# A change to a kernel

A Trainium2 kernel in raw Bass. Each change is traced through the code before it is run; then its result is given, and at the end why.

## The inputs

From the reference program:

~~~python
D_MODEL = 1024
BATCH = 1
SEQ = 1024
DEPTH = 1
D_MIX = D_MODEL
D_CONV = D_MIX // 2
N_CONV_HEADS = 8
CONV_WIDTH = 31
D_POOL = D_MIX - D_CONV
POOL_WINDOWS = (2, 4, 8, 16)
N_POOL_GROUPS = len(POOL_WINDOWS)
POOL_GROUP_DIM = D_POOL // N_POOL_GROUPS
D_IN = 2 * D_CONV + D_POOL
D_FF = 2816
FFN_CONV_WIDTH = 3
EPS = 1e-6
kernel_name = "hybrid_conformer_pool_convffn_block"
_drawn_inputs = setup_inputs
def setup_inputs(seed: int = 0) -> dict:
    key = jax.random.key(seed)
    ks = jax.random.split(key, 17)
    f32 = jnp.float32
    L = DEPTH
    def nrm(k, shape, scale):
        return jax.random.normal(k, shape, f32) * scale
    return {
        "x": jax.random.normal(ks[0], (BATCH, SEQ, D_MODEL), f32),
        "norm_mix_g": 1.0 + nrm(ks[1], (L, D_MODEL), 0.05),
        "w_in": nrm(ks[2], (L, D_MODEL, D_IN), D_MODEL ** -0.5),
        "conv_a_w": nrm(ks[3], (L, CONV_WIDTH, D_CONV), CONV_WIDTH ** -0.5),
        "conv_a_b": nrm(ks[4], (L, D_CONV), 0.02),
        "ln_a_g": 1.0 + nrm(ks[5], (L, D_CONV), 0.05),
        "ln_a_b": nrm(ks[6], (L, D_CONV), 0.02),
        "pool_w": nrm(ks[7], (L, N_POOL_GROUPS, POOL_GROUP_DIM, POOL_GROUP_DIM), POOL_GROUP_DIM ** -0.5),
        "pool_scale": 1.0 + nrm(ks[8], (L, D_POOL), 0.1),
        "w_out": nrm(ks[9], (L, D_MIX, D_MODEL), D_MIX ** -0.5),
        "norm_ffn_g": 1.0 + nrm(ks[10], (L, D_MODEL), 0.05),
        "w_up": nrm(ks[11], (L, D_MODEL, 2 * D_FF), D_MODEL ** -0.5),
        "conv_f_w": nrm(ks[12], (L, FFN_CONV_WIDTH, D_FF), FFN_CONV_WIDTH ** -0.5),
        "conv_f_b": nrm(ks[13], (L, D_FF), 0.02),
        "w_down": nrm(ks[14], (L, D_FF, D_MODEL), D_FF ** -0.5),
        "norm_final_g": 1.0 + nrm(ks[15], (D_MODEL,), 0.05),
    }
def setup_inputs(seed=0):
    import zlib
    import numpy as np
    out = dict(_drawn_inputs(seed))
    spreads = {}
    factors = {'conv_a_b': 3.925, 'ln_a_b': 7.258, 'conv_f_b': 6.64}
    for name, (base, spread) in spreads.items():
        noise = np.random.default_rng([zlib.crc32(name.encode()), seed]).standard_normal(out[name].shape)
        drawn = base * np.exp(spread * noise) if base else spread * noise
        out[name] = __import__('jax').numpy.asarray(drawn.astype(out[name].dtype))
    for name, factor in factors.items():
        out[name] = (out[name] * factor).astype(out[name].dtype)
    return out
~~~

## The kernel

This version passes the check below. Parts that the changes do not touch are left out, as marked.

~~~python
from contextlib import ExitStack
import concourse.bass as bass
from concourse import mybir
P = 128
BANK = 512
F32 = mybir.dt.float32
F32R = mybir.dt.float32r
ALU = mybir.AluOpType
ACT = mybir.ActivationFunctionType
def hybrid_block(nc, x, norm_mix_g, w_in, conv_a_w, conv_a_b, ln_a_g, ln_a_b, pool_w, pool_scale,
                 w_out, norm_ffn_g, w_up, conv_f_w, conv_f_b, w_down, norm_final_g, out):
    _, SEQ, D = x.shape
    DEPTH, TAPS, D_CONV = conv_a_w.shape
    GROUPS, GDIM = pool_w.shape[1:3]
    D_FF = w_down.shape[1]
    FTAPS = conv_f_w.shape[1]
# ... lines 17 to 20 left out
    HALF = SEQ // 2
    HT = TT // 2
    CT = D_CONV // P
# ... lines 24 to 39 left out
    CONV_SLOT = 3
    SLOT, J = {}, {}
# ... lines 42 to 66 left out
    J_IN = [J["in", n] for n in range(2 * CT + GROUPS)]
# ... lines 68 to 116 left out
    IN_COLS = (0, D_CONV, W2, D_CONV + W2, 2 * D_CONV + W2, 2 * D_CONV)
    OUT_ROWS = (0, 2, 6, 4)
    U_OUT = len(IN_COLS)
# ... lines 120 to 124 left out
    with ExitStack() as ctx:
        def sb(name, shape, dt=F32):
            return ctx.enter_context(nc.sbuf_tensor(name, shape, dt))
        def sem(name):
            return ctx.enter_context(nc.semaphore(name))
        ROWS = TAPS + 4
        BIAS, LN_G, LN_B, SCALE = range(TAPS, ROWS)
        HEAD = (TAPS + 1) * CT
        FROWS = (FTAPS + 1) * FT
        REST_ROWS = FROWS + (ROWS - TAPS - 1) * CT
        RING = 8
# ... lines 136 to 142 left out
        with ExitStack() as mixer:
            def early(name, shape, dt=F32):
                return mixer.enter_context(nc.sbuf_tensor(name, shape, dt))
# ... lines 146 to 149 left out
            with nc.sbuf_tensor("pw_hi", [P, GROUPS, P], F32R) as pw_hi:
                with nc.sbuf_tensor("pw_lo", [P, GROUPS, P], F32R) as pw_lo:
                    pass
            gain = early("gain", [P, D])
            prod = early("prod", [P, RING, HALF])
            conv = early("conv", [P, 2, CT, HALF])
            w_hi.append(early("w_hi2", [P, 2 * D], F32R))
            w_lo.append(early("w_lo2", [P, 2 * D], F32R))
            tokens = shared("tokens", [P, GROUPS, SEQ], F32)
            w_hi.append(early("w_hi3", [P, 2 * D], F32R))
            w_lo.append(early("w_lo3", [P, 2 * D], F32R))
            tmp = early("tmp", [P, 2, SEQ])
# ... lines 162 to 181 left out
        s12_hi = sb("s12_hi", [P, 2, HALF], F32R)
        s34_f = shared("s34_f", [P, 2, HALF], F32)
        s34 = sb("s34", [P, 2, HALF], F32R)
        s34_hi = sb("s34_hi", [P, 2, HALF], F32R)
        raw = sb("raw", [P, 2, 2 * D])
        x_sb = sb("x_sb", [P, TT, D])
        ident = sb("ident", [P, P])
        chan_head = sb("chan_head", [P, HEAD])
        chan_rest = sb("chan_rest", [P, REST_ROWS])
        inv_count = sb("inv_count", [P, WINDOWS[-1]])
        edge = sb("edge", [P, WINDOWS[-1]])
        gain_part = sb("gain_part", [P, KT])
        eps = sb("eps", [P, 1])
# ... lines 195 to 200 stand in the diff
        rstd = sb("rstd", [P, 4, TT])
        bn = sb("bn", [P, TT, 6])
        mean_var = sb("mean_var", [P, TT, 2])
        shift = sb("shift", [P, TT])
        head_rows = conv[:, 0, 0, 0:P]
        rest_rows = conv[:, 0, 0, P:2 * P]
        def chan_col(j, r):
            if r <= BIAS:
                return chan_head[:, r * CT + j:r * CT + j + 1]
            at = FROWS + (r - BIAS - 1) * CT + j
            return chan_rest[:, at:at + 1]
        def fchan_col(f, r):
# ... lines 213 to 218 stand in the diff
            return raw[:, 1, SEQ:2 * SEQ] if f == 1 else raw[:, 0, SEQ:2 * SEQ]
        def factor_raw(f, k):
            low, high = slice(0, HALF), slice(HALF, SEQ)
# ... lines 222 to 257 left out
        slot = [ctx.enter_context(nc.psum_tensor(f"slot{s}", [P, 2 * BANK], F32)) for s in range(4)]
        def slot_of(n):
            return slot[SLOT[n]]
# ... lines 261 to 272 left out
        chan_ready = sem("chan_ready")
# ... lines 274 to 287 left out
        u_done = sem("u_done")
        first_tap_done = sem("first_tap_done")
# ... lines 290 to 295 stand in the diff
        row_read = sem("row_read")
        tokens_half_made = sem("tokens_half_made")
# ... lines 298 to 374 left out
        LO_PIECES = [
            ("t1", 1, 0), ("t1", 0, 0), ("t1", 2, 0), ("t1", 3, 0), ("t1", 0, 1), ("t1", 3, 1), ("t1", 1, 1),
            ("t1", 2, 1), ("t1", 4), ("t1", 5), ("t1", 6), ("t1", 7), ("diff", 0), ("ya", 0, 0), ("ya", 0, 1),
            ("diff", 1), ("yb", 0), ("ya", 0, 2), ("ya", 0, 3), ("yb", 1), ("diff", 2), ("diff", 3), ("yb", 2),
            ("yb", 3), ("t2", 0), ("t2", 1), ("ya", 1, 0), ("ya", 1, 1), ("ya", 1, 2), ("ya", 1, 3), ("t2", 2),
# ... lines 380 to 417 stand in the diff
            return max(LO_DONE["t1", m, r] for r in parts) if m < HT else LO_DONE["t1", m]
        read |= {J_T1[m]: (act_lo_done, t1_low(m)) for m in range(TT)}
        for j in range(CT):
            read[J_IN[2 * j]] = (u_done, j + 1)
            read[J_IN[2 * j + 1]] = (sig_done, j + 1)
            read[J_IN[2 * CT + j]] = (tokens_ready, j + 1)
# ... lines 424 to 450 left out
        def _(sp):
            def load_x(m):
                sp.dma_start(x_sb[:, m, :], x_rows[:, m, :]).then_inc(x_loaded[m], 16)
            def load_gain(src):
                sp.dma_start(gain[:, :], src.broadcast_to([P, D])).then_inc(gain_loaded, 16)
            def load_unit(q):
                if q >= 2 + POOL_UNITS:
                    sp.wait_ge(lo_done, 2 * (q - 2 - POOL_UNITS) + 2)
                elif q >= 2:
                    sp.wait_ge(lo_pool_done, half_count(q - 2, 1))
                if q < U_OUT:
                    src = w_in_v[:, :, IN_COLS[q]:IN_COLS[q] + W2]
                else:
                    src = w_out_v[:, OUT_ROWS[q - U_OUT]:OUT_ROWS[q - U_OUT] + 2, :]
                sp.dma_start(whole(raw[:, q % 2, :], q < U_OUT), src).then_inc(raw_loaded[q % 2], 16)
            def load_half(q, t):
                at = IN_COLS[q] + t * P
                sp.dma_start(half_of(raw[:, q, :], True, t), w_in_v[:, :, at:at + P]).then_inc(half_loaded[2 * q + t], 16)
            def load_gate(f):
                if f > 1:
                    sp.wait_ge(block_lo, lo_count(BLOCK["up", 0 if f == 2 else f - 1, T4]))
                src = w_up_v[:, :, f * P:(f + 1) * P]
                sp.dma_start(gate_raw(f).rearrange("p (k n) -> p k n", k=KT), src)\
                  .then_inc(gate1_loaded if f == 1 else gate_loaded, 16)
            def load_value(f, a):
                if f > 1:
                    sp.wait_ge(block_lo, lo_count(BLOCK["up", 0 if f == 2 else f - 1, B22 if a else T3]))
                src = w_up_v[:, a * HT:(a + 1) * HT, D_FF + f * P:D_FF + (f + 1) * P]
# ... lines 479 to 484 left out
            def load_down(i, kk):
# ... lines 486 to 489 left out
                sp.wait_ge(block_lo, lo_count(BLOCK[last_read]))
                sp.dma_start(raw[:, 1, kk * SEQ:(kk + 1) * SEQ], w_down_v[:, 2 * i + kk, :])\
                  .then_inc(down_loaded[kk], 16)
            sp.dma_start(gain_part[:, :], norm_mix_g.rearrange("a (p c) -> (a p) c", p=P)).then_inc(gain_part_loaded, 16)
# ... lines 494 to 503 left out
            def load_rows(dst, at, src):
                rows = src.rearrange("r (c p) -> (r c) p", p=P)
                n = rows.shape[0]
                sp.dma_start(dst[at:at + n, :], rows).then_inc(consts_loaded, 16)
# ... lines 508 to 511 left out
                at = load_rows(rest_rows, at, v)
            sp.dma_start(pw_raw, pool_w_v).then_inc(pool_w_loaded, 16)
# ... lines 514 to 519 stand in the diff
            sp.wait_ge(lo_done, 2 * (U_FFN - POOL_UNITS))
            load_gate(1)
            load_value(1, 0)
            load_value(1, 1)
            for j in range(CT):
                for h in range(2):
                    sp.wait_ge(conv_done[h], JOINED[j, h])
# ... lines 527 to 538 left out
            sp.wait_ge(pe_done, J["up", FT - 1, B22] + 1)
            sp.dma_start(final_gain[:, :], norm_final_g.rearrange("(a d) -> a d", a=1).broadcast_to([P, D]))\
              .then_inc(final_gain_loaded, 16)
            for m in range(TT - 1):
                if m in POOL_TILES:
                    sp.wait_ge(pool_out_ready, POOL_TILES.index(m) + 1)
                else:
                    sp.wait_ge(out_ready, out_count(m))
                sp.dma_start(out_rows[:, m, :], raw[:, m % 4 // 2, (m % 2) * D:(m % 2 + 1) * D])\
                  .then_inc(stored[m % 4], 16)
            for c in range(2):
                sp.wait_ge(out_ready, out_count(TT - 2) + 1 + c)
                sp.dma_start(out_rows[:, TT - 1, c * BANK:(c + 1) * BANK],
                             raw[:, 1, D + c * BANK:D + (c + 1) * BANK]).then_inc(stored[3], 16)
            for b in range(4):
                sp.wait_ge(stored[b], 16 * (3 if b == 3 else 2))
        @block.gpsimd
        def _(pool):
            nc.gpsimd.memset(ident[:, :], 0.0).then_inc(ident_ready, 1)
            pool.wait_ge(ident_ready, 1)
            nc.gpsimd.affine_select(out=ident[:, :], in_=ident[:, :], compare_op=ALU.not_equal, fill=1.0,
                                    base=0, pattern=[[-1, P]], channel_multiplier=1).then_inc(ident_ready, 1)
# ... lines 561 to 566 stand in the diff
                nc.gpsimd.tensor_tensor(half_of(w_lo[s][:, :], True, t), half_of(raw[:, q % 2, :], True, t),
                                        half_of(w_hi[s][:, :].bitcast(F32), True, t),
                                        ALU.subtract).then_inc(lo_pool_done, 1)
            def window(g, b):
# ... lines 571 to 573 left out
                if g == GROUPS - 1:
                    if b == 0:
                        pool.wait_ge(u_done, CT)
                elif b == (g + 1) % 2:
                    pool.wait_ge(d_step, 3 * (GROUPS - 1 - g))
                w, dst = 2 ** b, tmp[:, b % 2, :]
                src = tmp[:, (b + 1) % 2, :] if b else tokens[:, g, :]
                if before + b:
                    pool.wait_ge(window_step, before + 2 * b)
                nc.gpsimd.tensor_tensor(dst[:, w:SEQ], src[:, w:SEQ], src[:, 0:SEQ - w],
                                        ALU.add).then_inc(window_step, 1)
                nc.gpsimd.tensor_copy(dst[:, 0:w], src[:, 0:w]).then_inc(window_step, 1)
            def add(j, h, s):
                n = product_count[j, h, s]
                if s == 1:
                    pool.wait_ge(first_tap_done, first_count[j, h])
# ... lines 590 to 595 stand in the diff
            def adds(j, h, first, end):
                for s in range(first, end):
                    add(j, h, s)
            def pool_w_lo():
                pool.wait_ge(pw_done, 1)
                nc.gpsimd.tensor_tensor(pw_lo[:, :, :], pw_raw, pw_hi[:, :, :].bitcast(F32),
                                        ALU.subtract).then_inc(pw_done, 1)
# ... lines 603 to 608 left out
            def s4_begin(m):
                q, cols, pair = tile_of(m)
                pool.wait_ge(s2_sum, q + 1)
                nc.gpsimd.tensor_tensor(sums_f[:, q, S4, 1], act_hi[:, HT:KT, pair].bitcast(F32),
                                        sums_f[:, q, S2, 1], ALU.subtract).then_inc(s4_part, 1)
# ... lines 614 to 618 left out
            def low(*key):
                n = BLOCK[key]
                pool.wait_ge(block_hi, n + 1)
                nc.gpsimd.tensor_tensor(block_at(n, 1), block_raw(n),
                                        block_at(n, 0).bitcast(F32), ALU.subtract).then_inc(block_lo, 1)
            def factor(f, k):
# ... lines 625 to 641 left out
                nc.gpsimd.tensor_tensor(factor_raw(f, k), factor_raw(f, a), factor_raw(f, b),
                                        ALU.subtract).then_inc(factor_done, 1)
            def part_factors_12(i):
                pool.wait_ge(down_loaded[0], 16 * (i + 1))
                pool.wait_ge(block_lo, lo_count(BLOCK["part", i, 0]))
                nc.gpsimd.tensor_tensor(part_weights(5), down_raw(1), down_raw(0), ALU.subtract).then_inc(part_factor, 1)
# ... lines 648 to 651 left out
                nc.gpsimd.tensor_tensor(part_weights(1), down_raw(3), part_weights(5), ALU.subtract).then_inc(part_factor, 1)
            def part_factors_34(i):
                nc.gpsimd.tensor_tensor(part_weights(2), down_raw(3), down_raw(1), ALU.subtract).then_inc(part_factor, 1)
                pool.wait_ge(block_lo, lo_count(BLOCK["part", i, 1]))
                nc.gpsimd.tensor_tensor(part_weights(3), down_raw(2), part_weights(1), ALU.subtract).then_inc(part_factor, 1)
# ... lines 657 to 661 left out
            pool_w_lo()
            adds(0, 0, 1, 3)
# ... lines 664 to 711 stand in the diff
            window(2, 2)
            add(3, 1, 3)
# ... lines 714 to 723 stand in the diff
            add(2, 1, 5)
            adds(3, 1, 6, 8)
            adds(2, 1, 6, 11)
            add(3, 1, 8)
            add(2, 1, 11)
            adds(3, 1, 9, 12)
            adds(2, 1, 12, 14)
            adds(3, 1, 12, 14)
# ... lines 732 to 809 left out
        def _(act):
            def norm_std(row, m):
# ... lines 812 to 817 left out
                src = slot[down_slot(m)][:, :] if row == FINAL else x_sb[:, m, :]
# ... lines 819 to 828 left out
            def half_hi(q, t):
# ... lines 830 to 841 left out
                nc.scalar.activation(half_of(w_hi[s][:, :], columns, t),
                                     half_of(raw[:, q % 2, :], columns, t), ACT.Copy).then_inc(hi_done, 1)
# ... lines 844 to 849 left out
            def consts_out(b):
                consts = slot_of(J_CONST)
                if b == 0:
                    act.wait_ge(pe_done, J_CONST + 1)
                    nc.scalar.activation(chan_head[:, :], consts[:, 0:HEAD], ACT.Copy).then_inc(chan_ready, 1)
                else:
                    nc.scalar.activation(chan_rest[:, :], consts[:, BANK:BANK + REST_ROWS],
                                         ACT.Copy).then_inc(chan_ready, 1)
            def first_sigmoid():
                act.wait_ge(gate_half_done, 2)
                act.wait_ge(pe_done, J_T1[6] + 1)
                nc.scalar.activation(tmp[:, 0, 0:HALF], slot_of(J_IN[1])[:, 0:HALF], ACT.Sigmoid)\
                  .then_inc(sig_half_done, 1)
            def pool_w_hi():
                act.wait_ge(pool_w_loaded, 16)
                act.wait_ge(normed, TT)
                nc.scalar.activation(pw_hi[:, :, :], pw_raw, ACT.Copy).then_inc(pw_done, 1)
            def gate_sigmoid(j):
                n = J_IN[2 * j + 1]
                act.wait_ge(pe_done, n + 1)
                if j >= 2:
                    act.wait_ge(u_done, j - 1)
                a = HALF if j == 0 else 0
                nc.scalar.activation(tmp[:, j % 2, a:SEQ], slot_of(n)[:, a:SEQ], ACT.Sigmoid).then_inc(sig_done, 1)
# ... lines 874 to 879 stand in the diff
                n = J_IN[2 * CT + 2]
                act.wait_ge(tokens_half_made, 1)
                nc.scalar.activation(tokens[:, 1, 0:HALF], slot_of(n)[:, 0:HALF], ACT.Copy)\
                  .then_inc(tokens_half_read, 1)
            def first_tap(j, h):
                if (j, h) == (0, 0):
                    act.wait_ge(u_half_done, 1)
                else:
                    act.wait_ge(u_done, j + 1)
                if (j, h) == (0, 1):
# ... lines 890 to 895 stand in the diff
            u_seen = set()
            def product(j, h, s):
                n = product_count[j, h, s]
                if n == 1:
                    act.wait_ge(chan_ready, 1)
                if n > RING:
                    act.wait_ge(light_step, add_count[in_order[n - 1 - RING]])
                if (j, h) == (0, 0):
                    act.wait_ge(u_half_done, 1)
# ... lines 905 to 910 stand in the diff
            def products(j, h, first, end):
                for s in range(first, end):
                    product(j, h, s)
# ... lines 914 to 920 left out
            def ln_z(h, i):
# ... lines 922 to 924 left out
                nc.scalar.activation(conv[:, h, i, :], slot_of(J_LN[h][i // 2])[:, bank], ACT.Identity,
                                     bias=shift[:, a + i:a + i + 1],
                                     scale=rstd[:, LN, a + i:a + i + 1]).then_inc(z_done, 1)
            def ln_silu(h, j):
# ... lines 929 to 931 left out
                nc.scalar.activation(y, y, ACT.Silu, scale=chan_col(j, LN_G),
                                     bias=chan_col(j, LN_B)).then_inc(silu_done, 1)
                act.wait_ge(silu_done, h * CT + j + 1)
                nc.scalar.activation(act_hi[:, j, h * HALF:(h + 1) * HALF], y,
                                     ACT.Copy).then_inc(act_hi_done, 1)
            def diff_hi(n):
# ... lines 938 to 940 left out
                else:
                    act.wait_ge(pe_done, J_IN[-1] + 1)
                act.wait_ge(d_step, 3 * (n + 1))
                nc.scalar.activation(act_hi[:, CT + g, :], tokens[:, g, :], ACT.Copy).then_inc(act_hi_done, 1)
            def pool_output(n):
                g = GROUPS - 1 - n
                act.wait_ge(pe_done, J_POOL[n] + 1)
                nc.scalar.activation(act_hi[:, CT + g, :], slot_of(J_POOL[n])[:, :], ACT.Copy,
                                     scale=chan_col(g, SCALE)).then_inc(act_hi_done, 1)
# ... lines 950 to 1013 left out
            def last_tap(f):
# ... lines 1015 to 1020 left out
                nc.scalar.activation(gv_bufs(f)[2], slot[gate_slot(f)][:, :], ACT.Identity,
                                     scale=fchan_col(f, FTAPS - 1), bias=fchan_col(f, FTAPS))\
# ... lines 1023 to 1095 left out
            products(0, 1, 2, 4)
# ... lines 1097 to 1106 left out
            product(0, 1, 12)
            product(0, 1, 11)
# ... lines 1109 to 1148 stand in the diff
            product(3, 0, 1)
            first_tap(3, 0)
            product(3, 0, 3)
            half_hi(5, 1)
            product(3, 0, 4)
# ... lines 1154 to 1165 stand in the diff
            half_hi(6, 1)
            product(3, 0, 8)
# ... lines 1168 to 1184 left out
            ln_silu(0, 1)
            diff_hi(1)
# ... lines 1187 to 1193 stand in the diff
            product(2, 1, 5)
            half_hi(8, 1)
# ... lines 1196 to 1202 stand in the diff
            product(2, 1, 8)
            product(3, 1, 6)
# ... lines 1205 to 1208 left out
            products(2, 1, 6, 8)
# ... lines 1210 to 1213 left out
            products(2, 1, 11, 13)
# ... lines 1215 to 1326 left out
            for m in range(TT - 1):
                act.wait_ge(x2_done, m + 1)
                norm_std(FINAL, m)
                if m in POOL_TILES:
                    act.wait_ge(rstd_done, 2 * TT + m + 1)
                    nc.scalar.activation(x_sb[:, m, :], slot[down_slot(m)][:, :], ACT.Copy,
                                         scale=rstd[:, FINAL, m:m + 1]).then_inc(scaled, 1)
# ... lines 1334 to 1349 left out
        def _(dve):
            def norm_apply(row, m):
# ... lines 1352 to 1363 left out
                if row == FINAL:
                    if m >= 4:
                        dve.wait_ge(stored[m % 4], 16)
                    dst, done = raw[:, m % 4 // 2, (m % 2) * D:(m % 2 + 1) * D], out_ready
                else:
                    dst, done = tmp[:, m % 2, :], normed
                g = final_gain if row == FINAL else gain
                src = slot[down_slot(m)][:, :] if row == FINAL else x_sb[:, m, :]
                nc.vector.scalar_tensor_tensor(dst, src, rstd[:, row, m:m + 1], g[:, :],
                                               ALU.mult, ALU.mult).then_inc(done, 1)
            def gain_out():
                dve.wait_ge(pe_done, J_GAIN + 1)
                nc.vector.tensor_copy(gain[:, :].rearrange("p (q c) -> p c q", c=KT),
                                      slot_of(J_GAIN)[:, :].rearrange("p (c q) -> p c q", c=KT)).then_inc(gain_made, 1)
            def transposed_lo(n, m, count, rows=slice(0, KT)):
                dve.wait_ge(act_hi_done, count)
                cols = slice(m * P, (m + 1) * P)
                nc.vector.tensor_tensor(act_lo[:, rows, cols],
                                        slot_of(n)[:, :].rearrange("p (k n) -> p k n", k=KT)[:, rows, :],
                                        act_hi[:, rows, cols].bitcast(F32), ALU.subtract).then_inc(act_lo_done, 1)
            def unit_lo(q, t):
                s, columns = W_SLOT[q], q < U_OUT
                dve.wait_ge(hi_done, 2 * q + t + 1)
                nc.vector.tensor_tensor(half_of(w_lo[s][:, :], columns, t),
                                        half_of(raw[:, q % 2, :], columns, t),
                                        half_of(w_hi[s][:, :].bitcast(F32), columns, t),
                                        ALU.subtract).then_inc(lo_done, 1)
            def t1_lo(m):
                transposed_lo(J_T1[m], m, HI_DONE["t1", m])
            def t1_half_lo(m, r):
                transposed_lo(J_T1[m], m, HI_DONE["t1", m, r], slice(r * HT, (r + 1) * HT))
# ... lines 1395 to 1401 stand in the diff
                a, e = max(h * HALF, s), (h + 1) * HALF
                dst = conv_sum[j, h][:, a - h * HALF:HALF]
                if s == LIGHT[j, h]:
                    if (j, h) == (0, 0):
                        dve.wait_ge(u_half_done, 1)
                        dve.wait_ge(act_lo_done, LO_DONE["t1", TT - 1])
                    else:
                        dve.wait_ge(u_done, j + 1)
                    dve.wait_ge(chan_ready, h + 1)
                    if (j, h) == (CT - 1, 1):
                        dve.wait_ge(conv_done[0], CT)
                    elif j:
                        dve.wait_ge(conv_done[h], JOINED[j - 1, h])
                    op = nc.vector.tensor_scalar(dst, u[:, j, a - s:e - s], tap, None, ALU.mult)
                else:
                    dve.wait_ge(conv_step, last_step[j, h])
                    op = nc.vector.scalar_tensor_tensor(dst, u[:, j, a - s:e - s], tap, dst, ALU.mult, ALU.add)
                op.then_inc(conv_step, 1)
                conv_count[0] += 1
                last_step[j, h] = conv_count[0]
            def join(j, h):
                a = LIGHT[j, h] if h == 0 else 0
                dve.wait_ge(conv_step, last_step[j, h])
                if LIGHT[j, h] > 1:
                    dve.wait_ge(light_step, add_count[j, h, LIGHT[j, h] - 1])
                dve.wait_ge(first_tap_done, first_count[j, h])
                nc.vector.tensor_tensor(conv[:, h, j, a:HALF], conv_sum[j, h][:, a:HALF], conv[:, h, j, a:HALF],
                                        ALU.add).then_inc(conv_done[h], 1)
            def taps(*runs):
                for n in range(max(r[2] for r in runs)):
                    for j, h, count in runs:
                        if n < count:
                            tap(j, h)
            def make_u(j, half=None):
# ... lines 1436 to 1441 stand in the diff
            def pool_difference(g):
                n = GROUPS - 1 - g
                w, sums = WINDOWS[g], tmp[:, g % 2, :]
# ... lines 1445 to 1448 left out
                nc.vector.tensor_tensor(edge[:, 0:w - 1], sums[:, 0:w - 1], inv_count[:, 0:w - 1],
                                        ALU.mult).then_inc(d_step, 1)
                nc.vector.scalar_tensor_tensor(tokens[:, g, w - 1:SEQ], sums[:, w - 1:SEQ], 1.0 / w,
                                               tokens[:, g, w - 1:SEQ], ALU.mult, ALU.subtract)\
                  .then_inc(d_step, 1)
                dve.wait_ge(d_step, 3 * n + 1)
                nc.vector.tensor_tensor(tokens[:, g, 0:w - 1], edge[:, 0:w - 1], tokens[:, g, 0:w - 1],
                                        ALU.subtract).then_inc(d_step, 1)
# ... lines 1457 to 1466 left out
            def ln_shift(h, b):
# ... lines 1468 to 1471 left out
                for i in range(a, a + 2):
                    nc.vector.tensor_scalar(shift[:, i:i + 1], mean_var[:, i, 0:1], rstd[:, LN, i:i + 1], -1.0,
                                            ALU.mult, ALU.mult).then_inc(ln_shift_done, 1)
# ... lines 1475 to 1625 left out
            def d3_low(i):
                dve.wait_ge(d3_hi_done, i + 1)
                nc.vector.tensor_tensor(s34[:, 0, :], s34_f[:, 0, :], s34_hi[:, 0, :].bitcast(F32),
                                        ALU.subtract).then_inc(d3_ready, 1)
            def d4_low(i):
                dve.wait_ge(d4_hi_done, i + 1)
                nc.vector.tensor_tensor(s34[:, 1, :], s34_f[:, 1, :], s34_hi[:, 1, :].bitcast(F32),
                                        ALU.subtract).then_inc(d4_ready, 1)
# ... lines 1634 to 1638 left out
            def add_pair(i, k, p):
# ... lines 1640 to 1648 left out
                dst = x_sb[:, HT * h + 2 * p:HT * h + 2 * p + 2, c * BANK:(c + 1) * BANK]
# ... lines 1650 to 1670 left out
            norm_apply(IN, 6)
            t1_lo(5)
# ... lines 1673 to 1678 stand in the diff
            taps((0, 0, 3))
            make_u(0, 1)
            taps((0, 1, 2))
            taps((0, 0, 3))
# ... lines 1683 to 1685 left out
            taps((0, 0, 2))
            taps((0, 1, 2))
            taps((0, 0, 5))
            tap(0, 1)
            tap(0, 0)
# ... lines 1691 to 1742 stand in the diff
            taps((3, 1, 2))
            unit_lo(7, 0)
# ... lines 1745 to 1750 left out
            ln_aggr(0, 1)
            tap(3, 1)
# ... lines 1753 to 1765 stand in the diff
            ya_lo(0, 3)
            pool_difference(1)
# ... lines 1768 to 1771 left out
            unit_lo(8, 1)
            diff_lo(3)
# ... lines 1774 to 1780 stand in the diff
            tap(2, 1)
            taps((3, 1, 2))
            tap(2, 1)
            taps((3, 1, 2))
            taps((2, 1, 2))
            x1(0)
            taps((2, 1, 2))
# ... lines 1788 to 1957 left out
        def _(pe):
# ... lines 1959 to 2031 left out
            def in_begin(n):
                q, t = order[n]
                assert last_in[SLOT[J_IN[n]]] in J_T1[:HT]
                last_in[SLOT[J_IN[n]]] = J_IN[n]
                pe.wait_ge(act_lo_done, max(t1_low(m, (0,)) for m in range(HT)))
                pe.wait_ge(lo_pool_done, half_count(q, t))
                column_part(slot_of(J_IN[n]), W_SLOT[q], t, 0, range(HT))
            def in_finish(n):
                q, t = order[n]
                pe.wait_ge(act_lo_done, max(t1_low(m, (1,)) for m in range(HT)))
                mm = column_part(slot_of(J_IN[n]), W_SLOT[q], t, 0, range(HT, KT))
# ... lines 2043 to 2048 stand in the diff
                    for j in range(CT):
                        cols = slice((2 * b + i) * P, (2 * b + i + 1) * P)
                        mm = nc.tensor.transpose(slot_of(n)[:, i * BANK + j * P:i * BANK + (j + 1) * P],
                                                 conv[:, h, j, cols], ident[:, :])
# ... lines 2053 to 2096 left out
            def product(f, k):
# ... lines 2098 to 2140 left out
                for kt in range(HT):
                    if k in summed:
                        mv = [sums[:, :, summed[k], v, kt, :] for v in range(2)]
                        dst = out_ap.rearrange("p (a n) -> p a n", a=HT)
                    else:
                        row = kt + (HT if k in (B21, T4) else 0)
                        mv = [a[:, row, bank[1 if k in (T1, T4) else 0]] for a in act]
                        dst = out_ap
# ... lines 2149 to 2365 left out
~~~

## The check

Each version is built for the chip and then run in the instruction-level simulator with its race detector on. The run must end, and the outputs must be finite and agree with the reference within bounds. A version can fail by a data race, a semaphore race, a deadlock, NaN or inf, wrong values, a read of memory that it has not written, or a refusal by the build. The simulator fills memory that was never written with NaN and refuses most reads of bytes that still belong to an earlier tile.

## Change 1, to the kernel above

~~~diff
--- before.py
+++ after.py
@@ -195,6 +195,7 @@
         warm = sb("warm", [P, 1])
         warm_end = sb("warm_end", [P, 1])
         warm_ln = sb("warm_ln", [P, 2])
+        pair_taps = sb("pair_taps", [P, TAPS // 2])
         IN, FFN, FINAL, LN = range(4)
         sumsq = sb("sumsq", [P, 3, TT])
         std = sb("std", [P, 4, TT])
@@ -213,6 +214,11 @@
             return chan_rest[:, r * FT + f:r * FT + f + 1]
         pw_raw = conv[:, 1, 0, :].rearrange("p (g d) -> p g d", g=GROUPS)
         u = x_sb[:, HT:TT, :]
+        SPLIT, ODD = 1, 2
+        even_u, odd_u = u[:, SPLIT, 0:HALF], u[:, SPLIT, HALF:SEQ]
+        u_pair = gain[:, 0:HALF]
+        odd_sum = tokens[:, 0, 0:HALF + 1]
+        split_out = conv[:, :, SPLIT, :].rearrange("p h (n a) -> p h n a", a=2)
         def gate_raw(f):
             return raw[:, 1, 0:SEQ] if f == 1 else raw[:, 0, 0:SEQ]
         def value_raw(f):
@@ -290,6 +296,10 @@
         product_done = sem("product_done")
         light_step = sem("light_step")
         conv_step = sem("conv_step")
+        pair_taps_made = sem("pair_taps_made")
+        odd_cleared = sem("odd_cleared")
+        u_pair_made = sem("u_pair_made")
+        even_out = sem("even_out")
         conv_done = [sem(f"conv_done{h}") for h in range(2)]
         out_used = sem("out_used")
         tokens_ready = sem("tokens_ready")
@@ -380,38 +390,35 @@
             ("t2", 3)]
         HI_DONE = {piece: n + 1 for n, piece in enumerate(HI_PIECES)}
         LO_DONE = {piece: n + 1 for n, piece in enumerate(LO_PIECES)}
-        JOINED = {(0, 0): 1, (0, 1): 1, (1, 0): 2, (1, 1): 2, (2, 0): 3, (2, 1): 3, (3, 0): 4, (3, 1): 4}
-        LIGHT = {(0, 0): 5, (0, 1): 20, (1, 0): 11, (2, 0): 11, (1, 1): 12, (3, 0): 10, (2, 1): 14, (3, 1): 14}
-        FIRST_TAPS = [(0, 0), (0, 1), (1, 0), (1, 1), (2, 0), (2, 1), (3, 0), (3, 1)]
+        JOINED = {(0, 0): 1, (1, 0): 2, (2, 0): 3, (3, 0): 4, (0, 1): 1, (1, 1): 2, (2, 1): 3, (3, 1): 4}
+        LIGHT = {(0, 0): 5, (0, 1): 20, (2, 0): 11, (2, 1): 14, (3, 0): 10, (3, 1): 14}
+        FIRST_TAPS = [
+            (0, 0), (0, 1), (1, 2), (2, 0), (2, 1), (3, 0), (3, 1)]
         PRODUCTS = [
             (0, 0, 2, 3), (0, 0, 1, 2), (0, 0, 3, 5), (0, 1, 1, 4), (0, 1, 5, 6), (0, 1, 9, 10), (0, 1, 7, 8),
-            (0, 1, 4, 5), (0, 1, 6, 7), (0, 1, 10, 11), (0, 1, 8, 9), (0, 1, 13, 14), (0, 1, 12, 13),
-            (0, 1, 11, 12), (0, 1, 15, 17), (1, 0, 2, 3), (1, 0, 1, 2), (0, 1, 14, 15), (0, 1, 17, 18),
-            (1, 0, 3, 5), (1, 0, 7, 8), (1, 0, 5, 7), (0, 1, 18, 20), (1, 0, 8, 10), (1, 1, 2, 3), (1, 1, 1, 2),
-            (2, 0, 1, 2), (1, 0, 10, 11), (2, 0, 4, 5), (2, 0, 3, 4), (2, 0, 2, 3), (1, 1, 3, 4), (2, 0, 5, 6),
-            (2, 0, 7, 8), (2, 1, 1, 2), (2, 0, 8, 9), (2, 0, 6, 7), (1, 1, 5, 7), (2, 0, 10, 11), (1, 1, 4, 5),
-            (2, 0, 9, 10), (3, 0, 2, 3), (3, 0, 1, 2), (3, 0, 3, 5), (1, 1, 7, 8), (3, 1, 1, 2), (3, 0, 7, 8),
-            (3, 0, 5, 6), (1, 1, 8, 10), (3, 0, 6, 7), (3, 1, 3, 4), (3, 0, 9, 10), (3, 0, 8, 9), (3, 1, 2, 3),
-            (2, 1, 3, 4), (2, 1, 2, 3), (1, 1, 10, 11), (2, 1, 5, 6), (3, 1, 4, 6), (1, 1, 11, 12), (2, 1, 8, 9),
-            (3, 1, 6, 7), (2, 1, 4, 5), (3, 1, 7, 8), (2, 1, 9, 10), (2, 1, 6, 8), (2, 1, 10, 11), (3, 1, 8, 9),
-            (2, 1, 11, 13), (3, 1, 9, 10), (2, 1, 13, 14), (3, 1, 10, 14)]
+            (0, 1, 4, 5), (0, 1, 6, 7), (0, 1, 10, 11), (0, 1, 8, 9), (0, 1, 13, 14), (0, 1, 12, 13), (0, 1, 11, 12),
+            (0, 1, 15, 17), (1, 2, 1, 3), (0, 1, 14, 15), (0, 1, 17, 18), (1, 2, 3, 8), (0, 1, 18, 20), (1, 2, 8, 11),
+            (2, 0, 1, 2), (1, 2, 11, 12), (2, 0, 4, 5), (1, 2, 12, 13), (2, 0, 3, 4), (1, 2, 13, 15), (2, 0, 2, 3),
+            (2, 0, 5, 6), (2, 0, 7, 8), (2, 1, 1, 2), (2, 0, 8, 9), (2, 0, 6, 7), (2, 0, 10, 11), (2, 0, 9, 10),
+            (3, 0, 2, 3), (3, 0, 1, 2), (3, 0, 3, 5), (3, 1, 1, 2), (3, 0, 7, 8), (3, 0, 5, 7), (3, 1, 3, 4),
+            (3, 0, 9, 10), (3, 0, 8, 9), (3, 1, 2, 3), (2, 1, 3, 4), (2, 1, 2, 3), (2, 1, 5, 6), (3, 1, 4, 6),
+            (2, 1, 8, 9), (3, 1, 6, 7), (2, 1, 4, 5), (3, 1, 7, 8), (2, 1, 9, 10), (2, 1, 6, 8), (2, 1, 10, 11),
+            (3, 1, 8, 9), (2, 1, 11, 13), (3, 1, 9, 10), (2, 1, 13, 14), (3, 1, 10, 14)]
         ADDS = [
-            (0, 0, 1, 5), (0, 1, 1, 14), (1, 0, 1, 2), (0, 1, 14, 15), (1, 0, 2, 3), (0, 1, 15, 16), (1, 0, 3, 4),
-            (0, 1, 16, 17), (1, 0, 4, 5), (0, 1, 17, 18), (1, 0, 5, 6), (0, 1, 18, 19), (1, 0, 6, 8),
-            (0, 1, 19, 20), (1, 0, 8, 9), (1, 1, 1, 2), (1, 0, 9, 10), (2, 0, 1, 2), (1, 0, 10, 11), (2, 0, 2, 3),
-            (1, 1, 2, 3), (2, 0, 3, 5), (1, 1, 3, 4), (2, 0, 5, 8), (2, 1, 1, 2), (2, 0, 8, 9), (1, 1, 4, 5),
-            (2, 0, 9, 10), (1, 1, 5, 7), (2, 0, 10, 11), (3, 0, 1, 5), (1, 1, 7, 8), (3, 0, 5, 7), (3, 1, 1, 2),
-            (3, 0, 7, 9), (1, 1, 8, 9), (3, 0, 9, 10), (3, 1, 2, 4), (2, 1, 2, 3), (1, 1, 9, 10), (2, 1, 3, 4),
-            (1, 1, 10, 12), (3, 1, 4, 5), (2, 1, 4, 5), (3, 1, 5, 6), (2, 1, 5, 6), (3, 1, 6, 8), (2, 1, 6, 11),
-            (3, 1, 8, 9), (2, 1, 11, 12), (3, 1, 9, 12), (2, 1, 12, 14), (3, 1, 12, 14)]
+            (0, 0, 1, 5), (0, 1, 1, 14), (1, 2, 1, 2), (0, 1, 14, 15), (1, 2, 2, 3), (0, 1, 15, 16), (1, 2, 3, 4),
+            (0, 1, 16, 17), (1, 2, 4, 5), (0, 1, 17, 18), (1, 2, 5, 6), (0, 1, 18, 19), (1, 2, 6, 8), (0, 1, 19, 20),
+            (1, 2, 8, 11), (2, 0, 1, 2), (1, 2, 11, 12), (2, 0, 2, 3), (1, 2, 12, 13), (2, 0, 3, 4), (1, 2, 13, 14),
+            (2, 0, 4, 5), (1, 2, 14, 15), (2, 0, 5, 8), (2, 1, 1, 2), (2, 0, 8, 11), (3, 0, 1, 7), (3, 1, 1, 2),
+            (3, 0, 7, 10), (3, 1, 2, 4), (2, 1, 2, 4), (3, 1, 4, 5), (2, 1, 4, 5), (3, 1, 5, 6), (2, 1, 5, 6),
+            (3, 1, 6, 8), (2, 1, 6, 11), (3, 1, 8, 9), (2, 1, 11, 12), (3, 1, 9, 12), (2, 1, 12, 14), (3, 1, 12, 14)]
         def counted(table):
             return {step: n + 1 for n, step in enumerate((j, h, s) for j, h, a, e in table for s in range(a, e))}
         first_count = {jh: n + 1 for n, jh in enumerate(FIRST_TAPS)}
         product_count = counted(PRODUCTS)
         add_count = counted(ADDS)
         in_order = [step for step, n in sorted(product_count.items(), key=lambda item: item[1])]
-        conv_sum = {jh: slot[CONV_SLOT][:, b * HALF:(b + 1) * HALF]
-                    for jh in LIGHT for b in [0 if jh == (CT - 1, 1) else jh[1]]}
+        conv_sum = {(j, h): slot[CONV_SLOT][:, b * HALF:(b + 1) * HALF]
+                    for j in range(CT) for h in range(2) for b in [0 if (j, h) == (CT - 1, 1) else h]}
         WINDOW_STEPS = [sum(2 * (k + 1) for k in range(g, GROUPS)) for g in range(GROUPS)]
         read = {J_CONST: (chan_ready, 2), J_GAIN: (gain_made, 1)}
         def t1_low(m, parts=(0, 1)):
@@ -514,6 +521,7 @@
             for q in range(2, U_FFN):
                 load_unit(q)
             sp.wait_ge(pe_done, J_POOL[-1] + 1)
+            sp.wait_ge(conv_done[1], JOINED[SPLIT, 1])
             load_gain(norm_ffn_g)
             sp.wait_ge(lo_done, 2 * (U_FFN - POOL_UNITS) - 2)
             load_up(0)
@@ -561,6 +569,7 @@
             nc.gpsimd.memset(eps[:, :], EPS).then_inc(small_ready, 1)
             for t in range(WINDOWS[-1]):
                 nc.gpsimd.memset(inv_count[:, t:t + 1], 1.0 / (t + 1)).then_inc(small_ready, 1)
+            nc.gpsimd.memset(odd_sum[:, 0:1], 0.0).then_inc(odd_cleared, 1)
             def half_lo(q, t):
                 s = W_SLOT[q]
                 pool.wait_ge(hi_done, half_count(q, t))
@@ -590,6 +599,10 @@
                 else:
                     pool.wait_ge(light_step, add_count[j, h, s - 1])
                 pool.wait_ge(product_done, n)
+                if h == ODD:
+                    dst = odd_sum[:, 1 + s:1 + HALF]
+                    nc.gpsimd.tensor_tensor(dst, dst, prod[:, (n - 1) % RING, s:HALF], ALU.add).then_inc(light_step, 1)
+                    return
                 dst = conv[:, h, j, (s if h == 0 else 0):HALF]
                 nc.gpsimd.tensor_tensor(dst, dst, prod[:, (n - 1) % RING, (s if h == 0 else 0):HALF],
                                         ALU.add).then_inc(light_step, 1)
@@ -664,48 +677,40 @@
             half_lo(2, 1)
             adds(0, 0, 3, 5)
             adds(0, 1, 1, 14)
-            add(1, 0, 1)
+            add(1, 2, 1)
             add(0, 1, 14)
-            add(1, 0, 2)
+            add(1, 2, 2)
             add(0, 1, 15)
-            add(1, 0, 3)
+            add(1, 2, 3)
             add(0, 1, 16)
-            add(1, 0, 4)
+            add(1, 2, 4)
             add(0, 1, 17)
-            add(1, 0, 5)
+            add(1, 2, 5)
             add(0, 1, 18)
-            adds(1, 0, 6, 8)
+            adds(1, 2, 6, 8)
             add(0, 1, 19)
-            add(1, 0, 8)
-            add(1, 1, 1)
-            add(1, 0, 9)
+            adds(1, 2, 8, 11)
             add(2, 0, 1)
-            add(1, 0, 10)
+            add(1, 2, 11)
             add(2, 0, 2)
-            add(1, 1, 2)
-            adds(2, 0, 3, 5)
-            add(1, 1, 3)
+            add(1, 2, 12)
+            add(2, 0, 3)
+            add(1, 2, 13)
+            add(2, 0, 4)
+            add(1, 2, 14)
             adds(2, 0, 5, 8)
             add(2, 1, 1)
-            add(2, 0, 8)
-            add(1, 1, 4)
-            add(2, 0, 9)
-            adds(1, 1, 5, 7)
-            add(2, 0, 10)
+            adds(2, 0, 8, 11)
             adds(3, 0, 1, 4)
             window(3, 0)
-            add(3, 0, 4)
-            add(1, 1, 7)
-            add(3, 0, 5)
+            adds(3, 0, 4, 6)
             window(3, 1)
             add(3, 0, 6)
             add(3, 1, 1)
             window(3, 2)
             add(3, 0, 7)
             window(3, 3)
-            add(3, 0, 8)
-            add(1, 1, 8)
-            add(3, 0, 9)
+            adds(3, 0, 8, 10)
             add(3, 1, 2)
             window(2, 0)
             window(2, 1)
@@ -714,10 +719,8 @@
             add(2, 1, 2)
             window(1, 0)
             window(1, 1)
-            add(1, 1, 9)
             window(0, 0)
             add(2, 1, 3)
-            adds(1, 1, 10, 12)
             add(3, 1, 4)
             add(2, 1, 4)
             add(3, 1, 5)
@@ -874,6 +877,8 @@
             def pool_tokens(g):
                 n = J_IN[2 * CT + GROUPS - 1 - g]
                 act.wait_ge(pe_done, n + 1)
+                if g == 0:
+                    act.wait_ge(conv_done[1], JOINED[SPLIT, 1])
                 a = HALF if g == 1 else 0
                 nc.scalar.activation(tokens[:, g, a:SEQ], slot_of(n)[:, a:SEQ], ACT.Copy).then_inc(tokens_ready, 1)
             def pool_tokens_half():
@@ -890,6 +895,11 @@
                     act.wait_ge(pw_done, 2)
                 if (j, h) in FIRST_TAPS[:2]:
                     act.wait_ge(chan_ready, 1)
+                if h == ODD:
+                    act.wait_ge(odd_cleared, 1)
+                    nc.scalar.activation(odd_sum[:, 1:1 + HALF], odd_u, ACT.Copy,
+                                         scale=chan_col(j, TAPS - 2)).then_inc(first_tap_done, 1)
+                    return
                 nc.scalar.activation(conv[:, h, j, :], u[:, j, h * HALF:(h + 1) * HALF], ACT.Identity,
                                      scale=chan_col(j, TAPS - 1), bias=chan_col(j, BIAS))\
                   .then_inc(first_tap_done, 1)
@@ -905,6 +915,10 @@
                 elif j not in u_seen:
                     u_seen.add(j)
                     act.wait_ge(u_done, j + 1)
+                if h == ODD:
+                    nc.scalar.activation(prod[:, (n - 1) % RING, s:HALF], odd_u[:, 0:HALF - s], ACT.Copy,
+                                         scale=chan_col(j, TAPS - 2 - 2 * s)).then_inc(product_done, 1)
+                    return
                 a = max(h * HALF, s)
                 nc.scalar.activation(prod[:, (n - 1) % RING, a - h * HALF:HALF], u[:, j, a - s:(h + 1) * HALF - s],
                                      ACT.Copy, scale=chan_col(j, TAPS - 1 - s)).then_inc(product_done, 1)
@@ -1109,40 +1123,34 @@
             product(0, 1, 15)
             gate_sigmoid(1)
             product(0, 1, 16)
-            first_tap(1, 0)
-            product(1, 0, 2)
-            product(1, 0, 1)
+            first_tap(1, 2)
+            products(1, 2, 1, 3)
             product(0, 1, 14)
             product(0, 1, 17)
-            product(1, 0, 3)
+            product(1, 2, 3)
             half_hi(4, 1)
-            product(1, 0, 4)
-            product(1, 0, 7)
-            products(1, 0, 5, 7)
+            products(1, 2, 4, 8)
             products(0, 1, 18, 20)
-            first_tap(1, 1)
-            product(1, 0, 8)
+            product(1, 2, 8)
             gate_sigmoid(2)
-            product(1, 0, 9)
-            product(1, 1, 2)
-            product(1, 1, 1)
+            products(1, 2, 9, 11)
             product(2, 0, 1)
-            product(1, 0, 10)
+            product(1, 2, 11)
             product(2, 0, 4)
+            product(1, 2, 12)
             product(2, 0, 3)
+            product(1, 2, 13)
             first_tap(2, 0)
+            product(1, 2, 14)
             half_hi(5, 0)
             product(2, 0, 2)
-            product(1, 1, 3)
             product(2, 0, 5)
             product(2, 0, 7)
             product(2, 1, 1)
             first_tap(2, 1)
             product(2, 0, 8)
             product(2, 0, 6)
-            products(1, 1, 5, 7)
             product(2, 0, 10)
-            product(1, 1, 4)
             gate_sigmoid(3)
             product(2, 0, 9)
             product(3, 0, 2)
@@ -1154,12 +1162,9 @@
             half_hi(6, 0)
             pool_tokens(3)
             first_tap(3, 1)
-            product(1, 1, 7)
             product(3, 1, 1)
             product(3, 0, 7)
-            product(3, 0, 5)
-            products(1, 1, 8, 10)
-            product(3, 0, 6)
+            products(3, 0, 5, 7)
             product(3, 1, 3)
             pool_tokens_half()
             product(3, 0, 9)
@@ -1187,7 +1192,6 @@
             pool_output(0)
             ln_silu(0, 2)
             ln_silu(0, 3)
-            product(1, 1, 10)
             half_hi(8, 0)
             pool_output(1)
             diff_hi(2)
@@ -1196,7 +1200,6 @@
             product(3, 1, 4)
             diff_hi(3)
             product(3, 1, 5)
-            product(1, 1, 11)
             pool_output(2)
             half_hi(9, 0)
             half_hi(9, 1)
@@ -1395,7 +1398,60 @@
             taps_made = {}
             conv_count = [0]
             last_step = {}
+            def make_pair_taps():
+                dve.wait_ge(chan_ready, 1)
+                odd_taps = chan_head[:, CT:HEAD - CT].rearrange("p (q e) -> p q e", e=2 * CT)
+                even_taps = chan_head[:, 2 * CT:HEAD].rearrange("p (q e) -> p q e", e=2 * CT)
+                nc.vector.tensor_tensor(pair_taps[:, :], odd_taps[:, :, SPLIT], even_taps[:, :, SPLIT],
+                                        ALU.add).then_inc(pair_taps_made, 1)
+            def make_u_pair():
+                dve.wait_ge(u_done, SPLIT + 1)
+                nc.vector.tensor_tensor(u_pair, even_u, odd_u, ALU.add).then_inc(u_pair_made, 1)
+            def split_tap(h):
+                j = SPLIT
+                m = taps_made.get((j, h), 0)
+                taps_made[j, h] = m + 1
+                if h == 0:
+                    tap = chan_col(j, TAPS - 1 - 2 * m)
+                else:
+                    tap = pair_taps[:, TAPS // 2 - 1 - m:TAPS // 2 - m] if m < TAPS // 2 else chan_col(j, 0)
+                src = (u_pair if h else even_u)[:, 0:HALF - m]
+                dst = conv_sum[j, h][:, m:HALF]
+                if m == 0:
+                    dve.wait_ge(u_done, j + 1)
+                    if h:
+                        dve.wait_ge(pair_taps_made, 1)
+                        dve.wait_ge(u_pair_made, 1)
+                    dve.wait_ge(conv_done[h], JOINED[j - 1, h])
+                    op = nc.vector.tensor_scalar(dst, src, tap, None, ALU.mult)
+                else:
+                    dve.wait_ge(conv_step, last_step[j, h])
+                    op = nc.vector.scalar_tensor_tensor(dst, src, tap, dst, ALU.mult, ALU.add)
+                op.then_inc(conv_step, 1)
+                conv_count[0] += 1
+                last_step[j, h] = conv_count[0]
+            def join_even():
+                j = SPLIT
+                dve.wait_ge(conv_step, last_step[j, 0])
+                dve.wait_ge(light_step, add_count[j, ODD, TAPS // 2 - 1])
+                nc.vector.scalar_tensor_tensor(split_out[:, :, :, 0],
+                                               conv_sum[j, 0].rearrange("p (h n) -> p h n", h=2), chan_col(j, BIAS),
+                                               odd_sum[:, 0:HALF].rearrange("p (h n) -> p h n", h=2),
+                                               ALU.add, ALU.add).then_inc(even_out, 1)
+                dve.wait_ge(even_out, 1)
+                nc.vector.tensor_tensor(odd_sum[:, 1:1 + HALF], conv_sum[j, 0], odd_sum[:, 1:1 + HALF],
+                                        ALU.add).then_inc(conv_done[0], 1)
+            def join_odd():
+                j = SPLIT
+                dve.wait_ge(conv_step, last_step[j, 1])
+                dve.wait_ge(conv_done[0], JOINED[j, 0])
+                nc.vector.scalar_tensor_tensor(split_out[:, :, :, 1],
+                                               conv_sum[j, 1].rearrange("p (h n) -> p h n", h=2), chan_col(j, BIAS),
+                                               odd_sum[:, 1:1 + HALF].rearrange("p (h n) -> p h n", h=2),
+                                               ALU.add, ALU.subtract).then_inc(conv_done[1], 1)
             def tap(j, h):
+                if j == SPLIT:
+                    return split_tap(h)
                 s = taps_made.get((j, h), LIGHT[j, h])
                 taps_made[j, h] = s + 1
                 tap = chan_col(j, TAPS - 1 - s)
@@ -1436,6 +1492,12 @@
                 dve.wait_ge(sig_half_done if half == 0 else sig_done, j + 1)
                 if j == 0:
                     dve.wait_ge(normed, TT)
+                if j == SPLIT:
+                    nc.vector.tensor_tensor(u[:, j, :].rearrange("p (a n) -> p n a", a=2),
+                                            slot_of(J_IN[2 * j])[:, :].rearrange("p (n a) -> p n a", a=2),
+                                            tmp[:, j % 2, :].rearrange("p (n a) -> p n a", a=2),
+                                            ALU.mult).then_inc(u_done, 1)
+                    return
                 a, e = (0, SEQ) if half is None else (half * HALF, (half + 1) * HALF)
                 nc.vector.tensor_tensor(u[:, j, a:e], slot_of(J_IN[2 * j])[:, a:e], tmp[:, j % 2, a:e],
                                         ALU.mult).then_inc(u_half_done if half == 0 else u_done, 1)
@@ -1673,6 +1735,7 @@
             norm_apply(IN, 7)
             t1_lo(6)
             t1_lo(7)
+            make_pair_taps()
             make_u(0, 0)
             taps((0, 0, 10))
             unit_lo(3, 0)
@@ -1691,52 +1754,31 @@
             taps((0, 1, 2))
             tap(0, 0)
             make_u(1)
+            make_u_pair()
             join(0, 0)
-            taps((0, 1, 2))
-            taps((1, 0, 6))
+            taps((0, 1, 3), (1, 0, 3))
             unit_lo(4, 0)
-            tap(1, 0)
-            tap(0, 1)
+            taps((1, 0, 5))
             unit_lo(4, 1)
-            taps((1, 0, 9))
+            taps((1, 0, 4))
             make_u(2)
-            tap(1, 0)
+            taps((1, 0, 4))
             join(0, 1)
-            tap(1, 1)
-            tap(1, 0)
-            taps((1, 1, 2))
-            tap(1, 0)
-            taps((1, 1, 2))
-            tap(1, 0)
-            join(1, 0)
-            taps((2, 0, 3))
+            taps((1, 1, 5))
+            join_even()
+            taps((2, 0, 5), (1, 1, 5))
             unit_lo(5, 0)
-            taps((2, 0, 5))
-            tap(1, 1)
-            tap(2, 0)
-            taps((1, 1, 2))
-            tap(2, 0)
-            tap(1, 1)
-            tap(2, 0)
+            taps((2, 0, 6), (1, 1, 6))
+            join_odd()
             make_u(3)
-            taps((2, 0, 7))
-            tap(1, 1)
-            taps((2, 0, 2))
-            tap(1, 1)
+            taps((2, 0, 9))
             join(2, 0)
             taps((3, 0, 3))
             unit_lo(5, 1)
-            tap(3, 0)
-            tap(1, 1)
-            taps((3, 0, 7))
-            taps((1, 1, 2))
-            taps((3, 0, 3))
+            taps((3, 0, 11))
             unit_lo(6, 0)
-            taps((3, 0, 2))
-            tap(1, 1)
-            taps((3, 0, 2))
+            taps((3, 0, 4))
             unit_lo(6, 1)
-            tap(1, 1)
             pool_difference(3)
             taps((3, 0, 3))
             join(3, 0)
@@ -1753,13 +1795,10 @@
             ln_shift(0, 1)
             diff_lo(0)
             unit_lo(7, 1)
-            tap(1, 1)
             pool_difference(2)
             ya_lo(0, 0)
             ya_lo(0, 1)
-            tap(1, 1)
             tap(3, 1)
-            tap(1, 1)
             diff_lo(1)
             yb_lo(0)
             ya_lo(0, 2)
@@ -1774,7 +1813,6 @@
             tap(3, 1)
             yb_lo(2)
             unit_lo(9, 0)
-            join(1, 1)
             tap(3, 1)
             unit_lo(9, 1)
             yb_lo(3)
@@ -2043,6 +2081,7 @@
                 mm.then_inc(gate_half_done, 1)
             def ln_tokens(h, b):
                 pe.wait_ge(conv_done[h], CT)
+                pe.wait_ge(conv_done[1], JOINED[SPLIT, 1])
                 n = J_LN[h][b]
                 slot_read(n)
                 for i in range(2):
~~~

### Trace

1. The hunks, in order.
- `pair_taps` is added, [P, 15] F32, 60 bytes per partition.
- The aliases are `even_u`/`odd_u` (x_sb row HT+1), `u_pair = gain[:, 0:HALF]`, `odd_sum = tokens[:, 0, 0:513]` and `split_out` (conv, both h, row 1).
- Four semaphores are added: `pair_taps_made`, `odd_cleared`, `u_pair_made`, `even_out`.
- The tables drop (1,0) and (1,1) from LIGHT, FIRST_TAPS, PRODUCTS and ADDS, and add (1,2) to the last three. `conv_sum` gets all (j, h).
- SP: `load_gain(norm_ffn_g)` waits also for `conv_done[1]`.
- GpSimd: a memset of `odd_sum[:, 0:1]`, an ODD branch in `add`, and a new add order.
- ScalarE: a wait in `pool_tokens(0)`, ODD branches in `first_tap` and `product`, and a new order.
- VectorE: `make_pair_taps`, `make_u_pair`, `split_tap`, `join_even`, `join_odd`, a de-interleaving `make_u(1)`, and a new order.
- TensorE: `ln_tokens` waits also for `conv_done[1]`.

2. Arithmetic. With E[m] = w[30-2m] and O[m] = w[29-2m], the outputs are even[n] = E*ue[n] + O*uo[n-1] and odd[n] = (E+O)*(ue+uo) - E*ue - O*uo. `split_tap(0)` uses `chan_col(j, TAPS - 1 - 2 * m)`: m=0 gives w30, m=7 gives w16, m=15 gives w0. The ODD product uses `TAPS - 2 - 2 * s`: s=1 gives w27, s=14 gives w1, and the first tap is w29. `odd_sum[1+n]` holds O*uo[n], so `odd_sum[:, 0:HALF]` is the shift by one with a zero in front. The formulas hold.

3. Does `pair_taps` hold the right pairs? HEAD = 32*4 = 128. `chan_head[:, 4:124]` split by e=8 at index 1 gives column 5+8q, row 1+2q, channel tile 1. `chan_head[:, 8:128]` gives row 2+2q. Index 14-m gives w[29-2m]+w[30-2m]. At m=15 the code takes `chan_col(j, 0)`. This closes.

4. Tap counts. (1,0) gets 3+5+4+4 = 16 and (1,1) gets 5+5+6 = 16, both full. In the replaced region (2,0) gets 5+6+9 = 20 = 31-11. (3,0) gets 3+11+4+3 = 21 = 31-10. (0,1) keeps 3 in that region. No tap is lost.

5. Product order. The table runs (1,2,1),(1,2,2),(0,1,14),(0,1,17),(1,2,3..7),(0,1,18..19),(1,2,8..10),(2,0,1),(1,2,11),(2,0,4),(1,2,12),(2,0,3),(1,2,13),(1,2,14),(2,0,2). The ScalarE calls come in the same order. Can the ring of 8 block `first_tap(2, 0)`, which `add(2, 0, 1)` needs? With n0 = product (2,0,1), the last product before that first tap is (1,2,13) = n0+5. It waits for the add of n0-3 = (1,2,8), which precedes `add(2, 0, 1)`. No cycle is found there.

6. Joins. `join_even` waits for the last `conv_step` of (1,0) and for the add (1,2,14). It writes even positions, then waits for `even_out` before overwriting `odd_sum[:, 1:]`, so its WAR is covered. `join_odd` waits for `conv_done[0]` >= 2 before reading that sum. `conv_done[1]` counts (0,1)=1, then `join_odd`=2. Each instruction has one tensor in PSUM (`conv_sum`), and the other tensor is in SBUF, which is within the Trainium skill's PSUM rule of at most one PSUM tensor input. `make_u(1)` likewise has one PSUM input.

7. `odd_sum` against the pool branch. `pool_tokens(0)` overwrites tokens row 0 only after `conv_done[1]` >= 2, which follows the last read in `join_odd`. The zero column is made by the GpSimd memset, and `first_tap(1, 2)` waits for `odd_cleared`. What `shared` lays under tokens is left out; nothing printed shows a conflict.

8. `u_pair` lies in `gain`. Who else owns those bytes? The allocation reads `with nc.sbuf_tensor("pw_hi", [P, GROUPS, P], F32R) as pw_hi:`, `with nc.sbuf_tensor("pw_lo", ...)`, `pass`, then `gain = early("gain", [P, D])`. Both `with` bodies end before `gain` is allocated, so their space is released and `gain` starts at the base of `pw_hi`. `pw_hi` is 4*128*4 = 2048 bytes, `pw_lo` the next 2048, and `gain` is 4096. Hence `gain[:, 0:HALF]`, 512 floats, is exactly `pw_hi`. The existing waits agree: `pool_w_hi` waits for `normed` >= TT, when `gain` has been used, and SP reloads `gain` only after `pe_done` reaches `J_POOL[-1] + 1`, when the pool products have been made.

9. Does `make_u_pair` come while `pw_hi` is live? `pool_w_hi` writes `pw_hi`, and `pool_w_lo()` reads it, raising `pw_done` to 2. ScalarE waits for `pw_done` 2 at `first_tap(0, 1)`, because `pw_raw` lies in conv[:, 1, 0]. `add` for (0,1) at s=1 needs that tap, and the ring makes later ScalarE products wait for those adds. `gate_sigmoid(1)` follows `product(0, 1, 15)`; its `sig_done` 2 lets `make_u(1)` run, then `make_u_pair` waits for `u_done` 2. The write to `gain[:, 0:HALF]` is therefore after `pw_hi` was made.

10. Is `pw_hi` read afterwards? The pool products J_POOL take the differences as operands. `pool_difference(3)`, the first, stands in the VectorE stream after `join_odd` and `make_u(3)`. `pool_output(0)` is later still. The TensorE lines of J_POOL are left out, but SP's wait on `J_POOL[-1]` before touching `gain` exists only for their reads of these bytes. No new line rewrites `pw_hi` between `make_u_pair` and those products, as `pool_w_hi` has its single increment of `pw_done` and its raw source has been overwritten by conv.

11. Race or wrong values? The write by VectorE is ordered after the making of `pw_hi` and of `pw_lo` by step 9. The products need `pool_difference` and `diff_lo` results, which VectorE issues after waiting for `u_pair_made`. Both sides are ordered by semaphores, so the overwrite need not show as a race. TensorE reads initialized, finite floats: ue+uo for channel tile 1 in place of the high part of the pool weights, with `pw_lo` intact.

12. Size of the error. The pool weights have scale 128^-0.5 = 0.088. Their high part is replaced by activation sums of several tenths, unrelated to them. All four groups take `pw_hi[:, g, :]`, so half of the mixer's channels feed wrong values into `w_out` and the residual, far above rounding.

13. Remaining places. SP's added wait protects `u_pair` from `load_gain` but not `pw_hi` from `u_pair`. `ln_tokens(0, b)` now waits for `conv_done[1]` >= 2, as `join_odd` writes odd positions of conv row 1 for h=0. VectorE issues `join_odd` before `join(3, 0)`, so this adds no cycle. The 60 bytes of `pair_taps` are small.

14. Weighing. The algebra, counts, ring order and join waits close. The fault is certain on every schedule: `make_u_pair` destroys `pw_hi` while the pool products still need it. The accesses are ordered and the data finite, so the forecast is wrong values; a race or ownership report on those same bytes is the lesser possibility.

Verdict before the run: it gives wrong values (chance of passing: 5 in 100).

### Result

The version read memory that it had not written, or went out of bounds.

~~~text
RuntimeError: Attempt to read data for sbuf tensor pw_hi (id: 13) accessed memory that's potentially conflicting with
  - gain (line 145, 
~~~

## Trying a fix

Steps 8 to 10 found this fault. The message, cut after "(line 145,", refuses a read of `pw_hi` (id 13) because its bytes now belong to `gain`, through which `make_u_pair` wrote. `u_pair` needs 512 floats that stay free until `join_odd`; conv row 3 is free until `first_tap(3, 1)`.

~~~diff
--- before.py
+++ after.py
@@ -217,5 +217,5 @@
         SPLIT, ODD = 1, 2
         even_u, odd_u = u[:, SPLIT, 0:HALF], u[:, SPLIT, HALF:SEQ]
-        u_pair = gain[:, 0:HALF]
+        u_pair = conv[:, 1, CT - 1, :]
         odd_sum = tokens[:, 0, 0:HALF + 1]
         split_out = conv[:, :, SPLIT, :].rearrange("p h (n a) -> p h n a", a=2)
~~~

`first_tap(3, 1)` waits for `u_done` 4, raised by `make_u(3)`. VectorE issues that after `join_odd`, which waits for the last tap that reads `u_pair`; so the overwrite is ordered, and no space or count changes. The SP wait on `conv_done[1]` stays and is harmless. Left-out code could still use conv[:, 1, 3, :] early, or the new split could hide a second fault, but the printed aliases touch only conv row 0. Chance of passing: 80 in 100.

The patched version passed the check.

The run confirms that the move cures the fault, with no wait added and nothing of the change given up; the patched version was not run on a chip. "the printed aliases touch only conv row 0" is false: `split_out` covers row 1, so row 3 is still clear. The freedom of row 3 holds for h = 1; `first_tap(3, 0)` writes the h = 0 half earlier. The SP wait on `conv_done[1]` is not needed for `gain`. The lines of the SP loads behind it are partly left out.

## Why change 1 failed

The rule that decides is the checker's: it refuses most reads of bytes that hold another tile's data, the read of `pw_hi` here included. Before the change, the pool products were done before `gain` was written again, since `sp.wait_ge(pe_done, J_POOL[-1] + 1)` precedes `load_gain(norm_ffn_g)`. By the code's order the weights would likely be overwritten with activation sums on a chip, so the results would likely be wrong.

The trace in hindsight. Steps 8 to 10 reached the overwrite. Steps 11 and 14 chose the wrong first failure. Step 11 says "TensorE reads initialized, finite floats", and step 14 ranks "a race or ownership report on those same bytes" as "the lesser possibility". That took for granted that the read would be carried out.

The statement of the check says that the simulator "refuses most reads of bytes that still belong to an earlier tile". The write and the read use two separately allocated names. Ordering by semaphores does not change the owner, so the refusal comes at the read, before any output is compared.

Step 12 describes what a chip would likely compute, not how this check ends. The recounts in steps 4 and 5 hold, and the patched version passes with the split taps, the ring order and the joins as the change wrote them.

To carry over. When a change parks scratch data in a buffer that was allocated over a released one, list every later read under the older name. If one follows the new write, with no write of those bytes under the older name in between, this simulator refuses most such reads even when semaphores order the two, so forecast the refusal before wrong values.
